# A change to a kernel

A Trainium2 kernel in raw Bass. Each change is traced through the code before it is run; then its result is given, and at the end why.

## The inputs

From the reference program:

~~~python
D_MODEL = 1024
BATCH = 1
SEQ = 256
DEPTH = 2
CHUNK = 64
Q_BLOCK = 128
N_MIXERS = 2
ATTN_HEADS = 8
ATTN_HEAD_DIM = 64
ATTN_WIDTH = ATTN_HEADS * 2 * ATTN_HEAD_DIM
ROPE_DIM = ATTN_HEAD_DIM // 4
ROPE_THETA = 500000.0
CONV_WIDTH = 3
CONV_CH = D_MODEL
D_FF = -(-8 * D_MODEL // (3 * 256)) * 256
ALPHA = (2 * DEPTH) ** 0.25
BETA = (8 * DEPTH) ** -0.25
N_ATTN_LAYERS = (DEPTH + 1) // 2
N_CONV_LAYERS = DEPTH // 2
LN_EPS = 1e-5
NEG_INF = -1e30
DEPTH_2 = 1
MIX_WIDTH = D_MODEL
N_MLSTM_HEADS = 4
MLSTM_HEAD_DIM = 128
MLSTM_WIDTH = N_MLSTM_HEADS * MLSTM_HEAD_DIM
N_SB_HEADS = 8
SB_HEAD_DIM = 64
SB_WIDTH = N_SB_HEADS * SB_HEAD_DIM
CONV_WIDTH_2 = 4
MLSTM_CHUNK = 128
SB_BLOCK = 128
PROJ_WIDTH = 4 * MLSTM_WIDTH + 2 * N_MLSTM_HEADS + 3 * SB_WIDTH
PROJ_SPLITS = (2 * MLSTM_WIDTH, 3 * MLSTM_WIDTH, 4 * MLSTM_WIDTH,
               4 * MLSTM_WIDTH + N_MLSTM_HEADS, 4 * MLSTM_WIDTH + 2 * N_MLSTM_HEADS)
MEM_TOKENS = 256
N_XATTN_HEADS = 4
PEER_HEADS = 8
def setup_inputs(seed=0):
    out = dict(first_inputs(seed))
    for name, value in second_inputs(seed + 1).items():
        if name != "x":
            out[name + "_2"] = value
    return out
def setup_inputs(seed=0):
    import zlib
    import numpy as np
    out = dict(_drawn_inputs(seed))
    spreads = {}
    factors = {'attn_lambda_q1': 4.624,
     'attn_lambda_k1': 3.393,
     'attn_lambda_q2': 8.0,
     'attn_subln_g': 5.514,
     'mix_norm_g_2': 2.765,
     'conv_b_2': 6.991,
     'igate_b_2': 64.0,
     'mlstm_norm_g_2': 5.313,
     'sb_norm_g_2': 5.862,
     'xattn_norm_g_2': 8.0,
     'mem_norm_g_2': 8.0,
     'ffn_norm_g_2': 53.854,
     'final_norm_g_2': 8.069}
    for name, (base, spread) in spreads.items():
        noise = np.random.default_rng([zlib.crc32(name.encode()), seed]).standard_normal(out[name].shape)
        drawn = base * np.exp(spread * noise) if base else spread * noise
        out[name] = __import__('jax').numpy.asarray(drawn.astype(out[name].dtype))
    for name, factor in factors.items():
        out[name] = (out[name] * factor).astype(out[name].dtype)
    return out
~~~

## The kernel

This version passes the check below. Parts that the changes do not touch are left out, as marked.

~~~python
import numpy as np
import concourse.bass as bass
from concourse import mybir
from concourse.alu_op_type import AluOpType as ALU
F32 = mybir.dt.float32
BF16 = mybir.dt.bfloat16
F32R = mybir.dt.float32r
U32 = mybir.dt.uint32
ACT = mybir.ActivationFunctionType
AX = mybir.AxisListType.X
P = 128
D = 1024
KT = D // P
S = 256
# ... lines 15 to 17 left out
NS = 3
NG = 3
UW = 1024
UR = 4
US = 3
GB = 4
# ... lines 24 to 29 stand in the diff
FEED = (2, 2, 2, 2, 2, 2, 1, 1, 1, 1, 1, 1, 1, 1, 1, 1, 1, 1, 1, 1)
TAILS = (2, 2, 2)
MEMORY = [("xk", i) for i in range(4)] + [("xv", i) for i in range(4)]
M = (3, 4, 5, 6)
# ... lines 34 to 41 left out
POOLED = ("xk", "xv", "wo", "xq", "xo")
SHARED = ("win", "wout")
HALVES = ("xk", "xv")
STEADY = ("gu0", "cin", "gu1", "pq")
# ... lines 46 to 48 left out
def flat(items):
    out = []
    for x in items:
        if x is None:
# ... lines 53 to 58 left out
class Lane:
    def __init__(self, eng, sem, turn=False):
        self.eng, self.sem, self.count, self.seen, self.turn = eng, sem, 0, {}, turn
    def wait(self, *after):
        for sem, value in flat(after):
            if self.seen.get(sem.name, 0) < value:
                self.seen[sem.name] = value
                self.eng.wait_ge(sem, value)
    def __call__(self, fn, *after, sig=True):
        self.wait(after, [(self.sem, self.count - 1)] if self.turn else None)
        r = fn(self.eng)
        if not sig:
            return None
        r.then_inc(self.sem, 1)
        self.count += 1
        return (self.sem, self.count)
    def dma(self, fn, sem, total, *after):
# ... lines 76 to 82 stand in the diff
    def sb(name, shape, dt=F32, off=None):
        size = int(np.prod(shape[1:])) * (2 if dt == BF16 else 4)
        size = -(-size // 32) * 32
        if off is None:
# ... lines 87 to 94 left out
    PE, AC, DV, GP, SP = (Lane(e, sem(n), t) for e, n, t in (
        (nc.tensor, "s_pe", False), (nc.scalar, "s_act", True), (nc.vector, "s_dve", True),
        (nc.gpsimd, "s_pool", False), (nc.sync, "s_sp", False)))
    banks = ctx.enter_context(nc.psum_tensor("banks", [P, 8, 512], F32))
    ps = [banks[:, i, :] for i in range(8)]
    free = [[] for _ in range(8)]
# ... lines 101 to 117 left out
    s_raw = [sem(f"s_raw{i}") for i in range(NR)]
    s_gn = [sem(f"s_gn{i}") for i in range(NG)]
    s_x, s_id, s_cst, s_lam, s_sub, s_mem, s_cw, s_c4, s_gw, s_gb = (
        sem(n) for n in ("s_x0", "s_id", "s_cst", "s_lam", "s_sub", "s_mem", "s_cw", "s_c4", "s_gw", "s_gb"))
    s_out, s_hs, s_gl, s_x1, s_iota = sem("s_out"), sem("s_hs"), sem("s_gl"), sem("s_x1"), sem("s_iota")
    hs = nc.dram_tensor("h_scratch", [P, 2, D], F32).ap()
    gel = nc.dram_tensor("gelu_scratch", [P, P, S], F32).ap()
    id_t = SP.dma(lambda e: e.dma_start(ident[:, :], a["ident"]), s_id, 16)
    split_a, split_v, done, raw_t = {}, {}, {}, {}
    def fetch(n):
# ... lines 128 to 131 left out
        raw_t[n] = SP.dma(lambda e: e.dma_start(raw[r][:, :], a[name][i]), s_raw[r], 16 * (n // NR + 1),
                          split_a.get(n - NR), split_v.get(n - NR))
    nsplit = [0]
    def split(upto):
        while nsplit[0] < min(upto, len(STREAM)):
# ... lines 137 to 139 left out
            lane = GP if name in POOLED or (name == "qkv" and n >= 6) or (name in SHARED and n % 2) or (name in STEADY and i < NS) else DV
            split_a[n], split_v[n] = [], []
            parts = [slice(0, CW // 2), slice(CW // 2, CW)] if n == 0 or name in HALVES or (name in STEADY and i < 1) else [slice(0, CW)]
            for c in parts:
                split_a[n].append(AC(lambda e: e.activation(wH[s][:, c], raw[r][:, c], ACT.Copy), raw_t[n], done[n - NS] if n >= NS else None))
                split_v[n].append(lane(lambda e: e.tensor_tensor(wL[s][:, c], raw[r][:, c], wH[s][:, c].bitcast(F32), ALU.subtract),
# ... lines 146 to 158 left out
    def load_gain(n):
# ... lines 160 to 162 left out
        gain_t[n] = GP.dma(lambda e: e.dma_start(gn[g][:, :], a["gains"][n:n + 1, :].broadcast_to([P, D])),
                           s_gn[g], 16 * (n // NG + 1), gain_use.get(n - NG))
# ... lines 165 to 171 left out
    x_t = [SP.dma(lambda e, j=j: e.dma_start(h[:, j, :], a["x"][:, j, :]), (s_x, s_x1)[j], 16) for j in range(2)]
    for n in range(NR):
        fetch(n)
# ... lines 175 to 180 stand in the diff
        k = i.shape[0]
        return PE(lambda e: e.transpose(o, i, ident[:k, :k]), *after, sig=sig)
    def whole(g):
# ... lines 184 to 188 left out
    def cols(bank, off, H, L, wh, wl, wcol, after, xt):
        for k in range(KT):
            w0 = k * 256 + wcol
            o = ps[bank][:, off:off + S]
            mm(o, wh[:, w0:w0 + P], H[:, k, :], k == 0, False, xt[k // 4], after[k // 4], free[bank] if k == 0 else None)
            mm(o, wh[:, w0:w0 + P], L[:, k, :], False, False)
            t = mm(o, wl[:, w0:w0 + P], H[:, k, :], False, k == KT - 1, sig=k == KT - 1)
# ... lines 196 to 203 left out
    def rows(name, order, H, L, after, tail=1):
        order = list(order)
        n = len(order) - tail
        def piece(c, w_, t, kk, begin, end, sig):
# ... lines 208 to 210 left out
            for part_, (l, w) in enumerate(((H, wh), (H, wl), (L, wh))):
                for e in range(2):
# ... lines 213 to 215 left out
                    tok = mm(ps[b][:, :], l[:, k, ts], w[:, w0:w0 + 512], first, last, after[c], wt[kk], free[b] if first else None,
                             sig=last or (sig and part_ == 2 and e == 1))
# ... lines 218 to 240 left out
    def blocks(name, c0, H, L, bank, xt):
        for c in range(2):
            idx, wh, wl, wt = take(name, c0 + c)
            for kk in range(4):
                k = 4 * c + kk
                for t in range(2):
                    ts = slice(t * P, t * P + P)
                    for part_, (l, w) in enumerate(((H, wh), (H, wl), (L, wh))):
                        last = k == KT - 1 and part_ == 2
                        tok = mm(ps[bank + t][:, :], l[:, k, ts], w[:, kk * 512:kk * 512 + 512], k == 0 and part_ == 0,
                                 last, xt[c], wt[kk // 2], free[bank + t] if k == 0 else None,
                                 sig=last or (kk == 3 and t == 1 and part_ == 2))
# ... lines 253 to 260 left out
    def part(dH, dL, src, *after):
        t1 = AC(lambda e: e.activation(dH, src, ACT.Copy), after)
        t2 = DV(lambda e: e.tensor_tensor(dL, src, dH.bitcast(F32), ALU.subtract), t1, after)
        return [t1, t2]
    def turn_half(nat, j, toks, H, L, after=None, banks_=(4, 5, 6, 7)):
        out_t = []
        for q in range(2):
            b = banks_[2 * j + q]
            for i in range(4):
                k = 4 * q + i
                t = transpose(ps[b][:, i * P:i * P + P], nat[:, j, k * P:k * P + P], toks[q], free[b], id_t, sig=i == 3)
            src = ps[b][:, :].rearrange("p (k t) -> p k t", k=4)
            r = part(H[:, 4 * q:4 * q + 4, j * P:j * P + P], L[:, 4 * q:4 * q + 4, j * P:j * P + P], src, t, after)
# ... lines 274 to 278 left out
    def turn_cols(name, bank, nat, toks, H, L, more=0):
# ... lines 280 to 285 left out
    def warm(fn):
        AC(lambda e: e.activation(lamv[:, 7:8], ident[:, 0:1], fn), id_t, (AC.sem, AC.count))
    def root(dst, src, mul, e, after):
        t = AC(lambda eng: eng.activation(src, src, ACT.Sqrt, scale=mul, bias=eps[:, e:e + 1]), after, eps_t)
        return lambda: DV(lambda eng: eng.reciprocal(dst, src), t)
    junk_t = [None]
    def square(src, bias, total, *after):
        if bias is None:
            junk_t[0] = AC(lambda e: e.activation(junk[:, :], src, ACT.Square, accum_out=total), after, junk_t[0])
        else:
            junk_t[0] = AC(lambda e: e.activation(junk[:, :], src, ACT.Square, bias=bias, accum_out=total), after, junk_t[0])
        return junk_t[0]
    def add_norm(banks_t, g, b, tmp, early=True, then=None):
        (gw, gt), (bw, bt) = gain(g), gain(b)
        half = [slice(0, 512), slice(512, D)]
        def add(j):
            t = []
            for e2 in range(2):
                hv = h[:, j, half[e2]]
                t.append(DV(lambda e: e.scalar_tensor_tensor(hv, hv, ALPHA, ps[2 * j + e2][:, :], ALU.mult, ALU.add,
                                                             accum_out=mv[:, j, e2:e2 + 1]), banks_t[2 * j + e2]))
                free[2 * j + e2] = [t[-1]]
            m = DV(lambda e: e.tensor_scalar(mv[:, j, 2:3], mv[:, j, 0:1], mv[:, j, 1:2], -1.0 / D, ALU.add, ALU.mult), t)
            return [t, m, square(h[:, j, :], mv[:, j, 2:3], rs[:, j, 0:1], m, t)]
        def scale(dst, j, after):
            return DV(lambda e: e.scalar_tensor_tensor(dst, h[:, j, :], mv[:, j, 2:3], gw[:, :], ALU.add, ALU.mult), after, gt)
# ... lines 312 to 334 left out
    def rms(src, j, toks, nat, g, after=None):
        gw, gt = gain(g)
        r = root(rs[:, j, 3:4], rs[:, j, 2:3], 1.0 / D, 1, square(src[:, j, :], None, rs[:, j, 2:3], toks))
        def rest():
            t = r()
            res = []
            for q in range(2):
                cs = slice(512 * q, 512 * q + 512)
# ... lines 343 to 348 left out
    def add_rms(banks_t, nat, g, after=None):
        sums, res = [], []
        for j in range(2):
            sums.append([])
            for e2 in range(2):
                k = 2 * j + e2
                hv = h[:, j, e2 * 512:e2 * 512 + 512]
                sums[j].append(DV(lambda e: e.tensor_tensor(hv, hv, ps[k][:, :], ALU.add), banks_t[k]))
                free[k] = [sums[j][-1]]
            res.append(rms(h, j, sums[j], nat, g, after))
        return sums, [f() for f in res]
# ... lines 360 to 371 left out
    QT = sb("QT", [P, 8, S], off=o)
    nat2 = sb("nat2", [P, 2, D], off=[o[0]])
    KTt = sb("KT", [P, 8, S], off=o)
# ... lines 375 to 387 left out
    cst_t = SP.dma(lambda e: e.dma_start(cst[:, :], a["consts"]), s_cst, 16)
    lam_t = SP.dma(lambda e: e.dma_start(lq[:, :, :].rearrange("p a b -> p (a b)"), a["lam"].broadcast_to([P, 256])), s_lam, 16)
    sub_t = SP.dma(lambda e: e.dma_start(sub[:, :], a["subg"].broadcast_to([P, P])), s_sub, 16)
    mem_t = SP.dma(lambda e: e.dma_start(nat[:, :, :], a["mem"]), s_mem, 16)
    iota_t = SP.dma(lambda e: e.dma_start(iota[:, :], a["iota"]), s_iota, 16)
# ... lines 393 to 404 left out
    def rope(w, q):
        res = []
        for j in range(2):
            z = QK[:, j, w * D + q * 512:w * D + q * 512 + 512].rearrange("p (g d) -> p g d", d=64)
            x1, x2 = z[:, :, 0:8], z[:, :, 8:16]
# ... lines 410 to 412 left out
            dep = [qk_t[2 * w + q, j], cst_t, list(rope_t)]
            m = [DV(lambda e, n=n, u=u, v=v: e.tensor_tensor(r[n], u, v, ALU.mult), dep)
                 for n, u, v in ((0, x1, c), (1, x2, s), (2, x2, c), (3, x1, s))]
            t = DV(lambda e: e.tensor_tensor(x1, r[0], r[1], ALU.subtract), m)
            res.append([dep, t, DV(lambda e: e.tensor_tensor(x2, r[2], r[3], ALU.add), m)])
# ... lines 418 to 421 left out
    def qk_turn(w, q, toks, bank):
        dst = QT if w == 0 else KTt
        for j in range(2):
            b = bank + j
            for i in range(4):
                hd = 4 * q + i
                tt = transpose(ps[b][:, i * P:i * P + P], QK[:, j, w * D + hd * P:w * D + hd * P + P], toks[j], free[b], sig=i == 3)
# ... lines 429 to 432 left out
    def mem_chunk(bank):
        name, c = MEMORY[mem_n[0]]
        mem_n[0] += 1
        if name == "xk":
            t = yield from pair_cols(name, c, bank, mH, mL, mt)
            dst, src = xk[:, 2 * c:2 * c + 2, :].rearrange("p a t -> p (a t)"), ps[bank][:, :]
        else:
            idx, wh, wl, wt = take(name, c)
            for j in range(2):
                ov, ts = ps[bank][:, j * S:j * S + S], slice(j * P, j * P + P)
                for k in range(KT):
                    kc = slice(k * S, k * S + S)
                    mm(ov, mH[:, k, ts], wh[:, kc], k == 0, False, mt[k // 4], wt[k // 4], free[bank] if k == 0 else None)
                    mm(ov, mH[:, k, ts], wl[:, kc], False, False)
                    t = mm(ov, mL[:, k, ts], wh[:, kc], False, k == KT - 1, sig=k == KT - 1)
# ... lines 448 to 474 left out
    next(v0)
    qk_turn(1, 0, rope_k, 6)
    units = [(hd, j) for hd in range(8) for j in range(2)]
# ... lines 478 to 493 stand in the diff
                                             accum_out=m[:, 2 + c:3 + c]), t) for c in range(2)]
        t = DV(lambda e: e.reciprocal(m[:, 4:6], m[:, 2:4]), ex)
        t2 = DV(lambda e: e.tensor_scalar(m[:, 6:7], m[:, 5:6], lamv[:, 5:6], None, ALU.mult), t, nlam_t)
        t = DV(lambda e: e.tensor_scalar(Sm[i][:, 0, 0:nk], Sm[i][:, 0, 0:nk], m[:, 4:5], None, ALU.mult), t)
        at_p[u] = DV(lambda e: e.scalar_tensor_tensor(Am[i][:, 0:nk], Sm[i][:, 1, 0:nk], m[:, 6:7], Sm[i][:, 0, 0:nk],
                                                      ALU.mult, ALU.add), t, t2, use_p.get(u - 2))
    def att_turn(u):
        hd, j = units[u]
        b, i = 6 + u % 2, u % 2
        for k in range(j + 1):
            t = transpose(ps[b][:, k * P:k * P + P], Am[i][:, k * P:k * P + P], at_p[u], free[b], sig=k == j)
        use_p[u] = t
        AT_t[u] = AC(lambda e: e.activation(AT[i][:, 0:j + 1, :].rearrange("p a b -> p (a b)"), ps[b][:, 0:P * (j + 1)], ACT.Copy), t, O_t.get(u - 2))
    def att_out(u):
        hd, j = units[u]
        b, i, g, n = 6 + u % 2, u % 2, u // 4 % 2, u % 4
        ov = ps[b][:, S:S + P]
        for k in range(j + 1):
            t = mm(ov, AT[i][:, k, :], V[:, k, hd * P:hd * P + P], k == 0, k == j, AT_t[u], qk_t[4 + hd // 4, k], sig=k == j)
        t1 = AC(lambda e: e.activation(Og[g][:, n, :], ov, ACT.Copy), t, o_t.get(u // 4 - 2))
        t2 = AC(lambda e: e.activation(junk[:, 0:P], ov, ACT.Square, accum_out=ss[g][:, 0, n:n + 1]), t, junk_t[0], on_t.get(u // 4 - 2))
        junk_t[0] = t2
        O_t[u] = [t1, t2]
        free[b] = [t1, t2]
# ... lines 518 to 522 left out
    def att_join(g, b):
        for n in range(4):
            t = transpose(ps[b][:, n * P:n * P + P], Og[g % 2][:, n, :], on_t[g], free[b], sig=n == 3)
        src = ps[b][:, :].rearrange("p (k t) -> p k t", k=2)
        o_t[g] = part(oH[:, 2 * g:2 * g + 2, :], oL[:, 2 * g:2 * g + 2, :], src, t, [T_t[x] for x in T_t])
        assert len(T_t) == 8
        free[b] = [o_t[g][1]]
    wo_t = []
    def att_fill():
        qkv_keep(4, 0, (yield from v0))
        yield
        qkv_keep(1, 2, (yield from blocks("qkv", 2, xH, xL, 2, xt)))
# ... lines 535 to 540 left out
        qkv_keep(3, 0, (yield from k1))
# ... lines 542 to 547 left out
        qkv_keep(5, 2, (yield from v1))
        yield
        for i in range(M[0]):
            (yield from mem_chunk(i % 2))()
            yield
        wo_t.extend((yield from rows("wo", range(4), oH, oL, o_t)))
    fill = att_fill()
    for u in range(20):
        if 2 <= u < 18:
            att_turn(u - 2)
        if u < 16:
            att_scores(u)
# ... lines 560 to 566 stand in the diff
            att_out(u - 2)
    warm(ACT.Sqrt)
# ... lines 569 to 574 stand in the diff
    tmp = [sb(f"tmp{i}", [P, D], off=[o[0] + 4096 * i]) for i in range(2)]
    tmp = [x[:, :] for x in tmp]
    sg = [sb(f"sg{i}", [P, S], off=o) for i in range(2)]
    fv = [sb(f"fv{i}", [P, S], off=o) for i in range(2)]
    o = [o[0] + 4096]
    def swiglu(layer, toks):
# ... lines 581 to 590 left out
            free[b] = [t2]
            t3 = AC(lambda e: e.activation(fH[:, f, :], fv[i][:, :], ACT.Copy), t2)
            f_t.append([t3, DV(lambda e: e.tensor_tensor(fL[:, f, :], fv[i][:, :], fH[:, f, :].bitcast(F32), ALU.subtract), t3)])
# ... lines 594 to 599 stand in the diff
    cw = sb("cw", [P, KT, 3], off=o)
    cw_t = GP.dma(lambda e: e.dma_start(cw[:, :, :], a["convw"]), s_cw, 16, wo_t)
    pad_t = [DV(lambda e, i=i: e.memset(up[i][:, 0:2], 0.0)) for i in range(2)]
    y_t = []
    for c in range(8):
        b, i = 4 + c % 4, c % 2
        if c == 0:
            tu, xt = turn_cols("cin", b, h, ln_t, xH, xL, M[2] - M[1])
# ... lines 608 to 612 left out
        free[b] = [t2]
        t = DV(lambda e: e.tensor_scalar(yc[:, c, :], up[i][:, 0:S], cw[:, c, 0:1], None, ALU.mult), t2, cw_t, pad_t)
        for q in (1, 2):
            t = DV(lambda e, q=q: e.scalar_tensor_tensor(yc[:, c, :], up[i][:, q:S + q], cw[:, c, q:q + 1], yc[:, c, :], ALU.mult, ALU.add), t)
        y_t.append(t)
    z_t = []
    for c in range(4):
# ... lines 620 to 625 left out
            free[b] = [t2]
            t3 = AC(lambda e: e.activation(fH[:, n, :], fv[i][:, :], ACT.Copy), t2)
            z_t.append([t3, DV(lambda e: e.tensor_tensor(fL[:, n, :], fv[i][:, :], fH[:, n, :].bitcast(F32), ALU.subtract), t3)])
# ... lines 629 to 634 stand in the diff
    gwt = sb("gwt", [P, KT, 8], off=o)
    gbt = sb("gbt", [4, 2], off=o)
    selt = sb("selt", [4, 4, P], off=o)
# ... lines 638 to 660 left out
    eL = sb("eL", [P, KT, S], F32R, off=o)
    c4_t = GP.dma(lambda e: e.dma_start(ct[:, :, :], a["conv4"]), s_c4, 16, dn_t)
    GP.dma(lambda e: e.dma_start(gwt[:, :, :], a["gatew"]), s_gw, 16, dn_t)
# ... lines 664 to 669 stand in the diff
            transpose(ps[7][:, 8 * j:8 * j + 4], gmm[:, j * P:j * P + P], t_mm, free[7])
            t = transpose(ps[7][:, 8 * j + 4:8 * j + 8], gng[:, j * P:j * P + P], t_ng, sig=True)
        gcv = ps[7][:, 0:16].rearrange("p (j a b) -> p j a b", j=2, a=2)
        t1 = DV(lambda e: e.tensor_scalar(gc[:, :, 0, :], gcv[:, :, 0, :], -1.0, None, ALU.mult), t)
        t2 = DV(lambda e: e.tensor_copy(gc[:, :, 1, :], gcv[:, :, 1, :]), t)
        free[7] = [t2]
# ... lines 676 to 683 left out
        free[b] = [sq_t[w, c]]
    t, xt = turn_cols("win", 4, xm, n_t, xH, xL, 8 - M[3])
    st_heads(0, 0, t)
    for g in range(2):
        for k in range(KT):
            for part_, (H, sig_) in enumerate(((xH, False), (xL, k == KT - 1))):
                t = mm(ps[0][0:4, g * S:g * S + S], gwt[:, k, 4 * g:4 * g + 4], H[:, k, :].bitcast(F32),
                       k == 0 and part_ == 0, k == KT - 1 and part_ == 1, xt, gw_t, free[0], sig=sig_ and g == 1)
    t_i = DV(lambda e: e.tensor_scalar(gi_i[:, :], ps[0][0:4, 0:S], gbt[:, 0:1], None, ALU.add), t, gw_t)
    t_f = DV(lambda e: e.tensor_scalar(g_f[:, :], ps[0][0:4, S:2 * S], gbt[:, 1:2], None, ALU.add), t, gw_t)
    free[0] = [t_f]
# ... lines 695 to 701 left out
    t_B = DV(lambda e: e.tensor_tensor_scan(gB[:, :], g2[:, :], g1[:, :], 0.0, ALU.mult, ALU.add), t, z0)
    t_c = DV(lambda e: e.tensor_tensor(gi_i[:, :], gi_i[:, :], gB[:, :], ALU.subtract), t_B, t_i)
    z0 = DV(lambda e: e.memset(g1[:, :], 0.0), t_B)
    t_mm = DV(lambda e: e.tensor_tensor_scan(gmm[:, :], g1[:, :], gi_i[:, :], 0.0, ALU.add, ALU.max), t_c, z0)
    t = DV(lambda e: e.tensor_tensor(gng[:, :], gB[:, :], gmm[:, :], ALU.add), t_mm)
# ... lines 707 to 718 left out
    def st_logits(g):
        for n in range(4):
            hd = 4 * g + n
            tl, rp = hd // 2, slice(64 * (hd % 2), 64 * (hd % 2) + 64)
            for m, (s_, t_) in enumerate(((0, 0), (1, 1), (0, 1))):
                t = mm(ps[n][:, m * P:m * P + P], ks[rp, tl, s_ * P:s_ * P + P], qs[rp, tl, t_ * P:t_ * P + P], True, True,
                       sq_t[0, tl // 2], sq_t[1, tl // 2], free[n], sig=n == 3 and m == 2)
        lg_t[g] = t
        old = [a_t.get(g - 1), sb_t.get(g - 1)]
        z_ = AC(lambda e: e.activation(zs[:, :, :], banks[:, 0:4, 0:384], ACT.Copy), t, old)
# ... lines 729 to 733 left out
        t = DV(lambda e: e.scalar_tensor_tensor(ze[:, :, :], zs[:, :, :], 0.0, ze[:, :, :], ALU.max, ALU.add), t)
        keep, sneg = (const(n).unsqueeze(1).broadcast_to([P, 4, S]) for n in ("keep", "sneg"))
        t2 = DV(lambda e: e.tensor_tensor(ze[:, :, 0:S], ze[:, :, 0:S], keep, ALU.mult), t)
        l_t[g] = [t2, DV(lambda e: e.tensor_tensor(zs[:, :, 0:S], zs[:, :, 0:S], sneg, ALU.add), t)]
    def st_sums(g):
        for n in range(4):
            mm(ps[n][:, 0:384], const("tri"), ze[:, n, :], True, True, l_t[g], free[n])
            t = PE(lambda e: e.matmul(ps[n][:, S:384], const("ones"), ze[:, n, P:S], start=False, stop=True, skip_group_check=True), sig=n == 3)
        t2 = DV(lambda e: e.scalar_tensor_tensor(zs[:, :, :], banks[:, 0:4, 0:384], -1.0, zs[:, :, :], ALU.mult, ALU.add), t, l_t[g])
# ... lines 743 to 745 left out
    def st_out(g):
        b = 6 + g
        for n in range(4):
            vc = slice(256 * g + 64 * n, 256 * g + 64 * n + 64)
            o0, o1 = ps[b][:, 64 * n:64 * n + 64], ps[b][:, 256 + 64 * n:256 + 64 * n + 64]
            mm(o0, ze[:, n, 0:P], vs[:, 0, vc], True, True, a_t[g], free[b], vs_t)
            mm(o1, ze[:, n, S:384], vs[:, 0, vc], True, False)
            t = mm(o1, ze[:, n, P:S], vs[:, 1, vc], False, True, sig=n == 3)
        sb_t[g] = t
        t1 = AC(lambda e: e.activation(sO[:, :, :], ps[b][:, :].rearrange("p (j d) -> p j d", j=2), ACT.Copy), t, e_t.get(2 + g - 1))
        free[b] = [t1]
        t = AC(lambda e: e.activation(sq[:, :, :], sO[:, :, :], ACT.Square), t1, sn_t.get(g - 1))
# ... lines 758 to 760 left out
        sv = sO[:, :, :].rearrange("p j (n d) -> p (j n) d", d=64)
        t = DV(lambda e: e.tensor_tensor(sv, sv, s[:, 1, :].unsqueeze(2).broadcast_to([P, 8, 64]), ALU.mult), t)
        gr = hg[:, 512 + 256 * g:512 + 256 * g + 256].unsqueeze(1).broadcast_to([P, 2, 256])
        sn_t[g] = DV(lambda e: e.tensor_tensor(sO[:, :, :], sO[:, :, :], gr, ALU.mult), t, hg_t)
    def st_join(g):
        b, c = 6 + g, 2 + g
        for kk in range(2):
            for j in range(2):
                n = 2 * kk + j
                t = transpose(ps[b][:, n * P:n * P + P], sO[:, j, kk * P:kk * P + P], sn_t[g], free[b], sig=n == 3)
        e_t[c] = part(eH[:, 2 * c:2 * c + 2, :], eL[:, 2 * c:2 * c + 2, :], ps[b][:, :].rearrange("p (k t) -> p k t", k=2), t)
        free[b] = [e_t[c][1]]
    silu_t, qp_t = {}, {}
    def ml_conv(c, b, t):
        i = c % 2
        t0 = AC(lambda e: e.activation(qp[i][:, :, 3:S + 3], ps[b][:, :].rearrange("p (a t) -> p a t", a=2), ACT.Copy), t, qp_t.get(c - 2), pad_t)
        m = [AC(lambda e, q=q: e.activation(qm[:, 2 * c + q, :], ps[b][:, q * S:q * S + S], ACT.Identity,
                                            scale=ct[:, 4 * q + c, 3:4], bias=ct[:, 4 * q + c, 4:5]), t, c4_t, lg_t[1]) for q in range(2)]
        free[b] = m
        for w in (2, 1, 0):
            m = [DV(lambda e, q=q: e.scalar_tensor_tensor(qm[:, 2 * c + q, :], qp[i][:, q, w:S + w], ct[:, 4 * q + c, w:w + 1], qm[:, 2 * c + q, :],
                                                          ALU.mult, ALU.add), t0, m[q], c4_t, pad_t) for q in range(2)]
# ... lines 783 to 787 left out
    def ml_scores(u):
        hd, j = munits[u]
        b, i, nk = 4 + u % 2, u % 2, P * (j + 1)
        mm(ps[b][:, 0:nk], qm[:, 2 * hd, j * P:j * P + P], qm[:, 2 * hd + 1, 0:nk], True, True, silu_t[hd], free[b])
        t = mm(ps[b][:, S:S + nk], selt[:, hd, :], gi_i[:, 0:nk], True, True, t_c, gw_t, sig=True)
        w_ = DV(lambda e: e.tensor_tensor(Wt[i][:, 0:nk], ps[b][:, S:S + nk], const("cmask")[:, j * S:j * S + nk], ALU.add), t, pm_t.get(u - 2), gc_t, t_ng)
        w_ = AC(lambda e: e.activation(Wt[i][:, 0:nk], Wt[i][:, 0:nk], ACT.Exp, bias=gc[:, j, 0, hd:hd + 1]), w_, gc_t)
        w_ = DV(lambda e: e.scalar_tensor_tensor(Pm[i][:, 0:nk], ps[b][:, 0:nk], float(P) ** -0.5, Wt[i][:, 0:nk], ALU.mult, ALU.mult,
                                                 accum_out=dn[u % 4][:, 0:1]), w_, pt_t.get(u - 2), mx_t.get(u - 4))
        pm_t[u] = w_
        free[b] = [w_]
# ... lines 799 to 801 left out
    def ml_turn(u):
        j, i, b = u % 2, u % 2, 6 + u % 2
        for k in range(j + 1):
            t = transpose(ps[b][:, k * P:k * P + P], Pm[i][:, k * P:k * P + P], pm_t[u], free[b], sig=k == j)
        pt_t[u] = t
        PT_t[u] = AC(lambda e: e.activation(PT[i][:, 0:j + 1, :].rearrange("p a b -> p (a b)"), ps[b][:, 0:P * (j + 1)], ACT.Copy), t, mx_t.get(u - 2))
    def ml_out(u):
        hd, j = munits[u]
        i, b, g, n = u % 2, 6 + u % 2, u // 4, u % 4
        ov = ps[b][:, S:S + P]
        for k in range(j + 1):
            t = mm(ov, PT[i][:, k, :], vm[:, k, hd * P:hd * P + P], k == 0, k == j, PT_t[u], vm_t[k], sig=k == j)
        mx_t[u] = DV(lambda e: e.scalar_tensor_tensor(mO[g][:, n, :], ov, dn[u % 4][:, 2:3], og[:, j, hd * P:hd * P + P], ALU.mult, ALU.mult),
                     t, rden[u], og_t[j])
        free[b] = [mx_t[u]]
# ... lines 817 to 821 left out
        mn_t["on", g] = [DV(lambda e, n=n: e.scalar_tensor_tensor(mO[g][:, n, :], mO[g][:, n, :], s[:, 1, n:n + 1],
                                                                   hg[:, (2 * g + n // 2) * P:(2 * g + n // 2) * P + P], ALU.mult, ALU.mult),
                            t, hg_t) for n in range(4)]
    def ml_join(g, b):
        for n in range(4):
            t = transpose(ps[b][:, n * P:n * P + P], mO[g][:, n, :], mn_t["on", g], free[b], sig=n == 3)
        e_t[g] = part(eH[:, 2 * g:2 * g + 2, :], eL[:, 2 * g:2 * g + 2, :], ps[b][:, :].rearrange("p (k t) -> p k t", k=2), t)
        free[b] = [e_t[g][1]]
# ... lines 830 to 850 left out
    def ml_fill():
        og_t.extend(keep_block(og, 2, (yield from blocks("win", 12, xH, xL, 2, xt)), ACT.Sigmoid))
        yield
        wout_t.extend((yield from rows("wout", (2, 3, 0, 1), eH, eL, e_t)))
# ... lines 855 to 860 left out
    for u in range(12):
# ... lines 862 to 871 left out
        for _ in range((1, 1, 0, 1, 0, 1, 1, 1, 0, 1, 0, 1)[u]):
# ... lines 873 to 878 left out
    for _ in fill:
# ... lines 880 to 883 left out
    aH = sb("aH", [P, KT, S], F32R, off=o)
    aL = sb("aL", [P, KT, S], F32R, off=o)
    pr = [sb(f"pr{i}", [P, 2, S], off=o) for i in range(2)]
# ... lines 887 to 892 stand in the diff
        qx_t[c] = AC(lambda e: e.activation(xq[:, 2 * c:2 * c + 2, :].rearrange("p a t -> p (a t)"), ps[c][:, :], ACT.Copy, scale=1.0 / 16), t, wout_t)
        free[c] = [qx_t[c]]
    def x_scores(hd):
        b, i = 4 + hd % 2, hd % 2
        for j in range(2):
            for k in range(2):
                t = mm(ps[b][:, j * S:j * S + S], xq[:, 2 * hd + k, j * P:j * P + P], xk[:, 2 * hd + k, :], k == 0, k == 1,
                       qx_t[hd], kx_t[hd], free[b], sig=j == 1 and k == 1)
        m = px[i]
        sv = ps[b][:, :].rearrange("p (j s) -> p j s", j=2)
        t = DV(lambda e: e.tensor_reduce(m[:, 0, :], sv, AX, ALU.max, negate=True), t, xp_t.get(hd - 2))
        ex = [AC(lambda e, j=j: e.activation(pr[i][:, j, :], sv[:, j, :], ACT.Exp, bias=m[:, 0, j:j + 1], accum_out=m[:, 1, j:j + 1]),
                 t, pp_t.get(hd - 2)) for j in range(2)]
        free[b] = ex
        t = DV(lambda e: e.reciprocal(m[:, 2, :], m[:, 1, :]), ex)
        xp_t[hd] = [DV(lambda e, j=j: e.tensor_scalar(pr[i][:, j, :], pr[i][:, j, :], m[:, 2, j:j + 1], None, ALU.mult), t) for j in range(2)]
    def x_turn(hd):
        i = hd % 2
        for k in range(2):
            for j in range(2):
                t = transpose(ps[6][:, (2 * k + j) * P:(2 * k + j) * P + P], pr[i][:, j, k * P:k * P + P], xp_t[hd], free[6], sig=k == 1 and j == 1)
        pp_t[hd] = t
        pT_t[hd] = AC(lambda e: e.activation(pT[i][:, :, :].rearrange("p k t -> p (k t)"), ps[6][:, :], ACT.Copy), t, ox_t.get(hd - 2))
        free[6] = [pT_t[hd]]
    def x_out(hd):
        for q in range(2):
            for k in range(2):
                t = mm(ps[7][:, q * S:q * S + S], xv[:, k, (2 * hd + q) * P:(2 * hd + q) * P + P], pT[hd % 2][:, k, :], k == 0, k == 1,
                       pT_t[hd], v_t, free[7], sig=q == 1 and k == 1)
        ox_t[hd] = t
        a_t[hd] = part(aH[:, 2 * hd:2 * hd + 2, :], aL[:, 2 * hd:2 * hd + 2, :], ps[7][:, :].rearrange("p (k t) -> p k t", k=2), t)
        free[7] = [a_t[hd][1]]
    def x_fill():
        for c in (2, 3):
            yield from x_query(c)
            yield
        xo_t.extend((yield from rows("xo", range(4), aH, aL, a_t)))
# ... lines 930 to 933 left out
    for hd in range(5):
# ... lines 935 to 944 left out
    for _ in fill:
        pass
    o = [OW - 16384]
    pn = sb("pn", [P, 2, D], off=o)
# ... lines 949 to 954 stand in the diff
        if c == 0:
            t, xt = turn_cols("pq", b, pn, n_t, xH, xL)
        else:
# ... lines 958 to 960 left out
        free[b] = [r[1]]
# ... lines 962 to 995 left out
    u_raw = [sem(f"s_u{i}") for i in range(UR)]
    ua, ub, udone, u_t = {}, {}, {}, {}
    def ufetch(n):
# ... lines 999 to 1001 left out
        if n < UR:
            c = max(m for m in range(len(STREAM)) if m % NR == k // 2)
            dep = [split_a[c], split_v[c]]
        else:
            dep = [ua[n - UR], ub[n - UR]]
        src = a["eu"][n] if n < P else a["ev"][n - P]
        u_t[n] = SP.dma(lambda e: e.dma_start(raw[k // 2][:, (k % 2) * UW:(k % 2) * UW + UW], src), u_raw[k], 16 * (n // UR + 1), dep)
    def usplit(n):
# ... lines 1010 to 1013 left out
        dep = udone[n - US] if n >= US else [split_a[last_chunk], split_v[last_chunk], done[last_chunk - 1], done[last_chunk - 2], n_t]
        ua[n] = AC(lambda e: e.activation(uH[s_][:, :], src, ACT.Copy), u_t[n], dep)
        lane = GP if n < P and n % 2 == 0 else DV
        ub[n] = lane(lambda e: e.tensor_tensor(uL[s_][:, :], src, uH[s_][:, :].bitcast(F32), ALU.subtract), ua[n], u_t[n], dep)
# ... lines 1018 to 1023 left out
    def sub_scores(j, q):
        b = q
        for i in range(4):
# ... lines 1027 to 1030 left out
            mm(ov, qH[:, hp, ts], wh[:, kc], True, False, wt, q_t, free[b])
            mm(ov, qH[:, hp, ts], wl[:, kc], False, False)
            t = mm(ov, qL[:, hp, ts], wh[:, kc], False, True, sig=i == 3)
        sc_t[j, q] = AC(lambda e: e.activation(sc[:, j, 4 * q:4 * q + 4, :].rearrange("p a b -> p (a b)"), ps[b][:, :], ACT.Copy), t)
        free[b] = [sc_t[j, q]]
        done[last_chunk] = t
    h_t = SP.dma(lambda e: e.dma_start(hs, h[:, :, :]), s_hs, 16, r_t)
    iob_t = GP(lambda e: e.iota(iob[:, :, :].rearrange("p i t -> p (i t)"), [[1, P], [0, GB]], base=0, channel_multiplier=0,
# ... lines 1039 to 1041 left out
    def top16(row, w_, vals, inds, dep):
        n = len(row)
        t = [DV(lambda e: e.max(vals[k][:, 0:8], row[k]), dep[k]) for k in range(n)]
# ... lines 1045 to 1048 left out
        t = [DV(lambda e: e.match_replace(w_[k], vals[k][:, 0:8], row[k], NEG), t[k]) for k in range(n)]
        yield
        t = [DV(lambda e: e.max(vals[k][:, 8:16], w_[k]), t[k]) for k in range(n)]
        yield
# ... lines 1053 to 1058 stand in the diff
            tops = []
            for q in range(4):
                r = range(4 * q, 4 * q + 4)
                yield from top16([sc[:, j, x, :] for x in r], [wk[x % 4][:, 0:P] for x in r], [tv[:, x, :] for x in r],
# ... lines 1063 to 1068 left out
            for hd in range(8):
                c_t.append(DV(lambda e: e.tensor_tensor(cv[:, hd, :, :], s1[:, hd, 0, :].unsqueeze(2).broadcast_to([P, 16, 16]),
                                                        s1[:, hd, 1, :].unsqueeze(1).broadcast_to([P, 16, 16]), ALU.add), tops, sc_t[1, 3]))
# ... lines 1072 to 1074 left out
            for q in range(2):
                r = range(4 * q, 4 * q + 4)
                yield from top16([cand[:, x, :] for x in r], [wk[x % 4][:, :] for x in r], [bv[:, x, :] for x in r],
# ... lines 1078 to 1088 left out
            yield
            e_t = []
            tfv = tf[:, :, :].rearrange("p (h c) k -> p h c k", c=2)
# ... lines 1092 to 1103 stand in the diff
        for i, src in enumerate((ei[0], ei[1], bv)):
            t = transpose(ps[b][:, i * P:i * P + P], src[:, :, :].rearrange("p a b -> p (a b)"), toks[i], free[b], sig=i == 2)
        ev_t.append(t)
# ... lines 1107 to 1113 left out
        free[b] = [g0]
# ... lines 1115 to 1122 left out
    def hots(bt):
# ... lines 1124 to 1127 left out
        te = DV(lambda e: e.tensor_tensor(oE[n][:, :, :], iob[:, :, :], wide(i1T), ALU.is_equal), sel_, iob_t, ab_t.get(bt - 2))
# ... lines 1129 to 1131 left out
    def gates(bt):
        n, b = bt % 2, 6 + bt % 2
        for m in range(GB):
            for i in range(3):
                t = mm(ps[b][:, m * P:m * P + P], oB[n][:, :, m], oA[n][i][:, :, m], i == 0, i == 2, hot_t[bt], free[b],
                       sig=i == 2 and m == GB - 1)
# ... lines 1138 to 1141 left out
        free[b] = [G_t[-1]]
    s_st = [sem(f"s_st{i}") for i in range(4)]
    st_t = {}
    def ex_in(i):
# ... lines 1146 to 1148 left out
        for k in range(KT):
            kc = slice(k * P, k * P + P)
            mm(ov, w_h[:, kc], xH[:, k, :], k == 0, False, wt, free[b], xt)
            mm(ov, w_h[:, kc], xL[:, k, :], False, False)
            t = mm(ov, w_l[:, kc], xH[:, k, :], False, k == KT - 1, sig=k == KT - 1)
        udone[i] = t
        t = AC(lambda e: e.activation(st[i % 4][:, :], ov, ACT.Gelu), t, st_t.get(i - 4), n_t)
        free[b] = [t]
        st_t[i] = SP.dma(lambda e: e.dma_start(gel[i], st[i % 4][:, :]), s_st[i % 4], 16 * (i // 4 + 1), t)
# ... lines 1158 to 1162 left out
    s_rb = [sem(f"s_rb{i}") for i in range(4)]
    rb_t, m_t, act_t = {}, {}, {}
    def ex_load(i):
        if i < P:
            rb_t[i] = SP.dma(lambda e: e.dma_start(st[i % 4][:, :], gel[i]), s_rb[i % 4], 16 * (i // 4 + 1),
                             st_t[i], st_t[P - 4 + i % 4], m_t.get(i - 4))
    def ex_gate(i):
# ... lines 1170 to 1172 left out
        m_t[i] = GP(lambda e: e.tensor_tensor(ga[i % NA][:, :].rearrange("p (j t) -> p j t", j=2),
                                                  st[i % 4][:, :].rearrange("p (j t) -> p j t", j=2), G[:, :, i, :], ALU.mult), rb_t[i], G_t, act_t.get(i - NA), ab)
# ... lines 1175 to 1182 left out
    def ex_out(i):
        n = P + i
        w_h, w_l, wt = uH[n % US], uL[n % US], [ua[n], ub[n]]
        for t in range(2):
            ts = slice(t * P, t * P + P)
            for part_, (l, w) in enumerate(((gH, w_h), (gH, w_l), (gL, w_h))):
                for e2 in range(2):
                    b = 2 * t + e2
                    last = i == P - 1 and part_ == 2
                    tok = mm(ps[b][:, :], l[i % NA][:, ts], w[:, e2 * 512:e2 * 512 + 512], i == 0 and part_ == 0, last,
                             act_t[i], wt, free[b] if i == 0 else None, sig=last or (t == 1 and part_ == 2 and e2 == 1))
# ... lines 1194 to 1199 left out
    for i in range(P):
# ... lines 1201 to 1213 left out
        if turned_t is not None:
            picks_keep(len(sel_t), turned_t)
            turned_t = None
        if found is not None and waited:
            turned_t = pend = picks_turn(len(sel_t), found)
            found = None
        waited = found is not None
        for _ in range(1 if sel_t or i % 2 else 2):
            if work is not None and found is None:
                found = work.send(pend)
                pend = None
                if found is not None and len(sel_t) == 1:
                    work = None
        if nh < len(sel_t) * NB // 2 and (work is None or i % 2 == 0):
# ... lines 1228 to 1256 left out
    SP.wait((s_out, 32))
# ... lines 1258 to 1350 left out
~~~

## The check

Each version is built for the chip and then run in the instruction-level simulator with its race detector on. The run must end, and the outputs must be finite and agree with the reference within bounds. A version can fail by a data race, a semaphore race, a deadlock, NaN or inf, wrong values, a read of memory that it has not written, or a refusal by the build. The simulator fills memory that was never written with NaN and refuses most reads of bytes that still belong to an earlier tile. The race detector takes semaphore waits and drains, with what follows from them, as order. Queue order serves between TensorE's matmuls and transposes, except in the row-tile case below; on another engine it does not order a compute instruction's write after an earlier compute instruction's read, whatever the distance. It also counts as data races, when nothing orders them, two engines on one PSUM bank and 32-partition quadrant, reads included; two matmuls from different row tiles of one tiling mode into one bank and quadrant; and two Pool instructions in which different Q7 cores both read or both write the same 16 partitions, the cores being counted from each operand's start partition. A wait on an engine's compute instruction covers its earlier compute instructions. Most reads of SBUF or PSUM bytes last written under another tensor's name are refused, padding included.

## Change 1, to the kernel above

~~~diff
--- before.py
+++ after.py
@@ -24,6 +24,7 @@
 NA = 3
 ALPHA = 4.0 ** 0.25
 LAM0 = 0.2
+PAUSE = (2, 2)
 BASE = 16512
 GAINS = ["mem", "ln1g0", "ln1b0", "ln2g0", "ln2b0", "ln1g1", "ln1b1", "ln2g1", "ln2b1",
          "mix", "heads", "xattn", "ffn"]
@@ -76,7 +77,7 @@
         self.wait(after)
         fn(self.eng).then_inc(sem, 16)
         return (sem, total)
-def build(nc, a, out, ctx):
+def build(nc, a, out, ctx, taps=None):
     def sem(name):
         return ctx.enter_context(nc.semaphore(name))
     at = [BASE]
@@ -175,6 +176,15 @@
     GP.wait(raw_t[NR - 1])
     for n in range(NG):
         load_gain(n)
+    ntap = [0]
+    def tap(name, ap, *after):
+        if taps is not None and name in taps:
+            ntap[0] += 1
+            GP.dma(lambda e: e.dma_start(taps[name], ap), s_tap, 16 * ntap[0], *after)
+            for lane in (GP, AC, DV, PE, SP):
+                lane.wait((s_tap, 16 * ntap[0]))
+    if taps is not None:
+        s_tap = sem("s_tap")
     def mm(o, l, r, start, stop, *after, sig=False):
         return PE(lambda e: e.matmul(o, l, r, start=start, stop=stop), *after, sig=sig)
     def transpose(o, i, *after, sig=False):
@@ -478,16 +488,16 @@
     at_p, use_p, AT_t, O_t, on_t, o_t = {}, {}, {}, {}, {}, {}
     def att_scores(u):
         hd, j = units[u]
-        i, nk, q = u % 2, P * (j + 1), hd // 4
+        b, i, nk, q = 4 + u % 2, u % 2, P * (j + 1), hd // 4
         dep = [T_t[0, j, q]] + [T_t[1, jj, q] for jj in range(j + 1)]
         for c in range(2):
             cs = slice(64 * c, 64 * c + 64)
-            t = mm(ps[4 + c][:, 0:nk], QT[cs, hd, j * P:j * P + P], KTt[cs, hd, 0:nk], True, True,
-                   dep, free[4 + c], sig=c == 1)
+            t = mm(ps[b][:, c * S:c * S + nk], QT[cs, hd, j * P:j * P + P], KTt[cs, hd, 0:nk], True, True,
+                   dep, free[b] if c == 0 else None, sig=c == 1)
         sv = Sm[i][:, :, 0:nk]
         mk = const("amask")[:, j * S:j * S + nk].unsqueeze(1).broadcast_to([P, 2, nk])
-        t = DV(lambda e: e.tensor_tensor(sv, banks[:, 4:6, 0:nk], mk, ALU.add), t, use_p.get(u - 2))
-        free[4] = free[5] = [t]
+        t = DV(lambda e: e.tensor_tensor(sv, ps[b][:, :].rearrange("p (c s) -> p c s", c=2)[:, :, 0:nk], mk, ALU.add), t, use_p.get(u - 2))
+        free[b] = [t]
         m = sm[i]
         t = DV(lambda e: e.tensor_reduce(m[:, 0:2], sv, AX, ALU.max, negate=True), t)
         ex = [AC(lambda e, c=c: e.activation(Sm[i][:, c, 0:nk], Sm[i][:, c, 0:nk], ACT.Exp, bias=m[:, c:c + 1],
@@ -560,7 +570,7 @@
         if u >= 6 and u % 4 == 2:
             att_norm(u // 4 - 1)
         if u >= 7 and u % 4 == 3:
-            att_join(u // 4 - 1, 6 + (u + 1) % 2)
+            att_join(u // 4 - 1, 4 + (u + 1) % 2)
         for _ in range(FEED[u]):
             next(fill)
         if 2 <= u < 18:
@@ -569,6 +579,7 @@
     for _ in fill:
         pass
     ln_t = add_norm(wo_t, "ln1g0", "ln1b0", [nat[:, 0, :], nat[:, 1, :]], False)
+    tap("ln1_0", h[:, :, :], ln_t)
     o = [OW]
     fH = sb("fH", [P, FT, S], F32R, off=o)
     fL = sb("fL", [P, FT, S], F32R, off=o)
@@ -594,6 +605,7 @@
         warm(ACT.Sqrt)
         return whole(rows(f"dn{layer}", range(FT // 2), fH, fL, [f_t[2 * c:2 * c + 2] for c in range(FT // 2)], TAILS[2 * layer]))
     ln_t = add_norm(swiglu(0, ln_t), "ln2g0", "ln2b0", tmp)
+    tap("ln2_0", h[:, :, :], ln_t)
     o = [OW + 8192]
     yc = sb("yc", [P, KT, S], off=o)
     up = [sb(f"up{i}", [P, S + 2], off=o) for i in range(2)]
@@ -629,6 +641,7 @@
         done[idx] = tb
     warm(ACT.Sqrt)
     ln_t = add_norm(whole(rows("cout", range(4), fH, fL, [z_t[2 * c:2 * c + 2] for c in range(4)], TAILS[1])), "ln1g1", "ln1b1", tmp)
+    tap("ln1_1", h[:, :, :], ln_t)
     dn_t = swiglu(1, ln_t)
     o = [OW]
     ct = sb("ct", [P, 8, 5], off=o)
@@ -664,6 +677,7 @@
     GP.dma(lambda e: e.dma_start(gbt[:, :], a["gateb"]), s_gw, 32, dn_t)
     gw_t = GP.dma(lambda e: e.dma_start(selt[:, :, :], a["sel"]), s_gw, 48, dn_t)
     ln_t, n_t = add_norm(dn_t, "ln2g1", "ln2b1", tmp, then=lambda j, t: rms(h, j, t, xm, "mix", dn_t))
+    tap("ln2_1", h[:, :, :], ln_t)
     pad_t = [DV(lambda e, i=i: e.memset(qp[i][:, :, 0:3], 0.0), dn_t) for i in range(2)]
     def gates_turn():
         for j in range(2):
@@ -887,6 +901,7 @@
     pT = [sb(f"pT{i}", [P, 2, S], off=o) for i in range(2)]
     px = [sb(f"px{i}", [P, 3, 2], off=o) for i in range(2)]
     r_t, n_t = add_rms(wout_t, xn, "xattn", wout_t)
+    tap("x1", h[:, :, :], r_t)
     qx_t, xp_t, pp_t, pT_t, ox_t, a_t, xo_t = {}, {}, {}, {}, {}, {}, []
     def x_query(c):
         t = first_q if c == 0 else (yield from pair_cols("xq", c, c, xH, xL, xt))
@@ -949,6 +964,7 @@
     qH = sb("qH", [P, 16, S], F32R, off=o)
     qL = sb("qL", [P, 16, S], F32R, off=o)
     r_t, n_t = add_rms(xo_t, pn, "ffn", xo_t)
+    tap("x2", h[:, :, :], r_t)
     q_t = []
     for c in range(8):
         b = 4 + c % 4
@@ -1053,6 +1069,9 @@
         top_t[:] = [DV(lambda e: e.max_index(inds[k][:, 8:16], vals[k][:, 8:16], w_[k]), t[k]) for k in range(n)]
         yield
     top_t = []
+    def pause(j):
+        for _ in range(PAUSE[j]):
+            yield
     def route():
         prev = None
         for j in range(2):
@@ -1092,12 +1111,12 @@
             for i in range(2):
                 t = DV(lambda e: e.tensor_tensor(eq[:, :, :], bf[i][:, :, :].rearrange("p a b -> p (a b)").unsqueeze(2).broadcast_to([P, P, 16]),
                                                  iota[:, 0:16].unsqueeze(1).broadcast_to([P, P, 16]), ALU.is_equal), f_t[i], e_t[-1:], iota_t)
-                yield
+                yield from pause(j)
                 ev = eq[:, :, :].rearrange("p (h k) a -> p h k a", h=8)
                 t = DV(lambda e: e.tensor_tensor(ev, ev, tfv[:, :, i, :].unsqueeze(2).broadcast_to([P, 8, 16, 16]), ALU.mult), t, tf_t)
-                yield
+                yield from pause(j)
                 e_t.append(DV(lambda e: e.reduce_sum(ei[i][:, :, :].rearrange("p a b -> p (a b)"), eq[:, :, :], AX), t, g_t))
-                yield
+                yield from pause(j)
             prev = (yield (e_t[0], e_t[1], g_t))
     def picks_turn(j, toks):
         b = j
~~~

### Trace

1. Hunks in order.
- `PAUSE = (2, 2)`: a constant read by `pause(j)`.
- `build(..., taps=None)`: a new default argument.
- `tap(...)`, `ntap`, `s_tap`: a debugging DMA on the Pool queue plus waits on five lanes, all behind `taps is not None`.
- `att_scores`: the two score matmuls of a unit move from banks 4 and 5 (one each) into the two halves of bank `b = 4 + u % 2`. The mask add reads `ps[b]`, and `free[b]` replaces `free[4] = free[5]`.
- `att_join`: bank `6 + (u + 1) % 2` becomes `4 + (u + 1) % 2`.
- Six `tap(...)` calls on `h`: after four add_norms and two add_rms.
- `pause(j)` and three `yield from pause(j)` in `route`: the picks generator yields more often.

2. Taps. `tap` tests `taps is not None and name in taps`. With the default None the body never runs, `s_tap` is not created, and no lane waits. The closure names `s_tap` only inside the guarded branch. The arguments `ln_t` and `r_t` exist at each call, and `h[:, :, :]` only builds a view. No instruction is added unless the caller passes taps, and the caller's lines are left out. Nothing printed passes them.

3. Shapes in `att_scores`. For u = 0: hd = 0, j = 0, b = 4, nk = 128. The matmuls write columns 0:128 and 256:384 of bank 4. For u = 1: j = 1, b = 5, nk = 256, columns 0:256 and 256:512. For u = 15: b = 5, nk = 256. The highest column is 512, so one bank holds each unit.
The view `rearrange("p (c s) -> p c s", c=2)[:, :, 0:nk]` is [128, 2, nk], matching `sv` and the mask. The mask add has one PSUM input and one SBUF mask, which VectorE may take. Shapes close.

4. Does the second `start=True` damage the first result? Both matmuls are single, with start and stop True. The Trainium skill's PSUM page says that `first_mm` clears the bits of the bank and leaves the data. Nothing accumulates onto columns 0:nk afterwards, so the values of c = 0 survive the flag. This question closes on values.

5. Reuse of bank b between units. Unit 2 writes bank 4 again with `free[4]`, which is the VectorE mask add of unit 0 unless something newer replaced it. The c = 0 matmul waits on it. The c = 1 matmul follows on the same lane, and its `None` drops only a wait that the sequencer has already passed. Reader against writer is ordered.

6. Which part of the array does each score matmul use? The operands are `QT[cs, hd, ...]` and `KTt[cs, hd, 0:nk]` with `cs = slice(64 * c, 64 * c + 64)`.
- c = 0: SBUF partitions 0 to 63, 64 contraction rows, row tile at row 0.
- c = 1: partitions 64 to 127, 64 contraction rows, row tile at row 64.
The skill's TensorE page gives the row position of a tile from where `lhsT`/`rhs` start in SBUF. So these are two different row tiles of one tiling mode.
Output of both: 128 partitions, because `QT[cs, hd, j * P:j * P + P]` has 128 columns, so all four quadrants of the bank are written.

7. Where did they land before? `ps[4 + c]`: row tile 0 to bank 4, row tile 64 to bank 5. Across units, bank 4 saw only row tile 0 from scores, and a wait on the VectorE read stood between units. After the change both tiles of u = 0 land in bank 4, quadrants 0 to 3.

8. Is there any wait between them? The c = 0 call has `sig=c == 1`, which is False, so it posts no semaphore. The c = 1 call passes `dep` and `None`. The `dep` values were recorded in `self.seen` by the c = 0 call, so `Lane.wait` emits nothing. PE is built with `turn` False, so no self-wait is added. The two matmuls sit back to back, with only queue order between them.
The PSUM page says that two TensorE writes from different row tiles of one tiling mode into one bank × quadrant raise `PSUM_COLLISION`, quoting the vendor that software must synchronise them. The check likewise excludes row tiles from queue order. Disjoint columns (0:128 against 256:384) do not help, since the rule is by bank and quadrant.

9. Could another reading spare it? `st_logits` also uses 64-row operands, `rp = slice(64 * (hd % 2), ...)`. There `ps[n]` takes one `hd` = 4g + n, so all three matmuls of a bank share one row tile, and g = 1 keeps the same parity per bank. That code gives no instance of two half-height tiles meeting in a bank without a wait. The suspicion stands: u = 0 already meets it, and every one of the 16 units repeats it.

10. `att_join`. At u = 7, g = 0 goes to bank 4. `att_scores(7)` used bank 5, and bank 4 was last used by scores(6), whose mask add is in `free[4]`; the transposes wait for it. Then `free[4] = [o_t[g][1]]`, the VectorE subtract that itself waited on the ScalarE copy, so scores(8) in bank 4 is ordered after both readers. At u = 19 the bank is again 4, and `free[4]` is left for later users. The turns inside the fill stand on left-out lines. This hunk shows no fault.

11. `route`. Each `yield` becomes two yields of None, six more per j. The value sent as `pend` arrives at `prev = (yield (...))`, since `send` resumes exactly there on the first call after a find; the pauses receive None or discard nothing needed. The order of VectorE instructions in the chain stays the same, while other work interleaves differently. With 128 trips of the loop, six more steps at two per trip and six at one per trip delay picks by about nine trips. Whether the hots still finish inside the loop depends on left-out lines, so no finding is drawn.

12. Weighing. The taps are inert, and the join closes through `free`. The pauses show no fault in the printed lines. The score pair is certain on every build: two matmuls from row tiles 0 and 64 into bank 4, quadrants 0 to 3, with no wait between. It is met at the first attention unit, long before `route`. The forecast is a data race of the PSUM kind, reported for the c = 1 score matmul of u = 0 against the c = 0 one.

Verdict before the run: it fails with a data race (chance of passing: 4 in 100).

### Result

The version failed with a data race.

~~~text
PsumBankConflict: PSUM bank conflict (core 0): PE WRITE(banks) and the earlier PE WRITE(banks) both use PSUM bank 4, partitions 0-31, and nothing orders them: the earlier instruction is PE instruction #169 and engine PE is only synchronized with PE instructions through #164. PSUM collision: two Tensor Engine matmuls from different row tiles (stationary operands at SBUF partitions 0 and 64, tiling mode 64x128) write the same PSUM bank quadrant (partitions 0-127 and 0-127) without ordering. The PE array runs different row tiles of one tiling mode concurrently; on trn2 this is NRT error 1004 (PSUM_COLLISION) at 4 or more fp32 columns per matmul and silently wrong sums at 1-2 columns.
Prior Instruction I-568 :  PE Matmult wait:S[s_act]>=28 out=[dt.float32@banks_set+2048:[[4096, 128], [1, 128]]] in=[dt.float32@KT_90_set:[[2048, 64], [1, 128]], dt.float32@QT_88_set:[[2048, 64], [1, 128]]] start_tensor_calc=True stop_tensor_calc=True tile_size=(64, 128) tile_position=(0, 0) 
Current Instruction I-569 :  PE Matmult out=[dt.float32@banks_set+2304:[[4096, 128], [1, 128]]] in=[dt.float32@KT_90_set+131072:[[2048, 64], [1, 128]], dt.float32@QT_88_set+131072:[[2048, 64], [1, 128]]] start_tensor_calc=True stop_tensor_calc=True tile_size=(64, 128) tile_position=(64, 0)  update:S[s_pe]++1
~~~

## Trying a fix

Steps 6 to 8 found it: I-568 (PE instruction #169, stationary partition 0) and I-569 (partition 64) write bank 4, and PE is synchronized only through #164. The second score matmul must wait for the first to complete; that keeps one bank per unit.

~~~diff
--- before.py
+++ after.py
@@ -494,5 +494,5 @@
             cs = slice(64 * c, 64 * c + 64)
             t = mm(ps[b][:, c * S:c * S + nk], QT[cs, hd, j * P:j * P + P], KTt[cs, hd, 0:nk], True, True,
-                   dep, free[b] if c == 0 else None, sig=c == 1)
+                   dep, free[b] if c == 0 else t, sig=True)
         sv = Sm[i][:, :, 0:nk]
         mk = const("amask")[:, j * S:j * S + nk].unsqueeze(1).broadcast_to([P, 2, nk])
~~~

The first score matmul now posts `s_pe`, and the second waits for that count, so the two row tiles are ordered in all 16 units. The mask add still waits on the later token, and `free[b]` orders units. Sixteen more increments of `s_pe` shift no count, because tokens come from `Lane.count`. The remaining risk is a hidden fault: the added pauses in `route` delay the picks, and the loop's tail is left out. Chance of passing: 88 in 100.

The patched version passed the check.

The run confirms that a wait on the first matmul's token ends the race; the patched version was not run on a chip. It cures the fault, keeps the change and gives up only the overlap of the two row tiles within a unit. The forecast's "shift no count" is false: `self.count += 1` raises later `s_pe` values, and the tokens rise with them. No run tested the pauses, the join or active taps alone.

## Why change 1 failed

The rule that decides the case is on the Trainium skill's PSUM page: software must order TensorE writes from different row tiles of one tiling mode into one bank and quadrant, and disjoint columns do not excuse them. Before the change `ps[4 + c]` gave each row tile its own bank, so the pair needed no wait. A chip would be harmed: the page measured error 1004 at 4 or more fp32 columns, and 128 or 256 are written here.

The trace in hindsight. The forecast of the failure was right, and steps 6 to 8 decided it.

Step 11 is false in "six more steps at two per trip". The loop has `range(1 if sel_t or i % 2 else 2)`, so before the first pick two steps fall only on even trips. Six steps then take four trips, and with six more at one per trip the delay is about ten trips, not "about nine".

That loop line is printed. The doubt that step 11 left to left-out lines is settled for the simulator: the patched version keeps the pauses and passes, and the `att_join` move to bank 4 (step 10) passes with them. With `taps` at its default None the taps add no instruction (step 2). Nothing printed passes taps, so the pass is no evidence for them when active.

To carry over. When a change packs matmul outputs into fewer PSUM banks, compare the start partitions of their SBUF operands: two row tiles of one tiling mode (here 0 and 64) need separate banks or quadrants, or an order between them from a semaphore wait or a drain, even where their columns are disjoint.
